# Attention and mLSTM overlap: row sums, P·V evacuation and head-norm scaling moved later, with some Vector instructions pinned to program order

A Trainium2 kernel in Tile, reviewed for correctness before it was run.

## The reference

~~~python
import jax, jax.numpy as jnp
from jax import lax
import numpy as np
D_MODEL = 1024
BATCH = 1
SEQ = 2048
DEPTH = 1
MLSTM_HEADS = 4
MLSTM_HEAD_DIM = 128
MLSTM_WIDTH = MLSTM_HEADS * MLSTM_HEAD_DIM
MLSTM_CHUNK = 128
N_GATES = 4 * MLSTM_HEADS
MLA_HEADS = 4
QK_NOPE = 128
QK_ROPE = 64
V_HEAD = 128
Q_LORA = 256
KV_LORA = 128
MLA_WIDTH = MLA_HEADS * V_HEAD
Q_BLOCK = 128
ROPE_THETA = 10000.0
D_MIX = MLSTM_WIDTH + MLA_WIDTH
OFF_Q = 0
OFF_K = OFF_Q + MLSTM_WIDTH
OFF_V = OFF_K + MLSTM_WIDTH
OFF_O = OFF_V + MLSTM_WIDTH
OFF_G = OFF_O + MLSTM_WIDTH
OFF_CQ = OFF_G + N_GATES
OFF_CKV = OFF_CQ + Q_LORA
OFF_KR = OFF_CKV + KV_LORA
IN_COLS = OFF_KR + QK_ROPE
D_FF = 2816
CONV_WIDTH = 3
PLE_DIM = 256
EPS = 1e-6
kernel_name = 'hybrid_mlstm_mla_convffn_block'
def rms_norm(x, g):
    xf = x.astype(jnp.float32)
    y = xf * lax.rsqrt(jnp.mean(xf * xf, axis=-1, keepdims=True) + EPS)
    return (y * g.astype(jnp.float32)).astype(x.dtype)
def dwconv3_centred(x, w, b):
    xp = jnp.pad(x, ((0, 0), (1, 1), (0, 0)))
    return xp[:, :-2] * w[0] + xp[:, 1:-1] * w[1] + xp[:, 2:] * w[2] + b
def apply_rope(x, cos, sin):
    xf = x.astype(jnp.float32)
    x1, x2 = jnp.split(xf, 2, axis=-1)
    return jnp.concatenate([x1 * cos - x2 * sin, x2 * cos + x1 * sin], axis=-1).astype(x.dtype)
def mlstm_chunkwise(q, k, v, i_pre, f_pre):
    b, nh, s, dh = q.shape
    L = MLSTM_CHUNK
    nc = s // L
    qc = q.reshape(b, nh, nc, L, dh)
    kc = k.reshape(b, nh, nc, L, dh)
    vc = v.reshape(b, nh, nc, L, dh)
    log_f = jax.nn.log_sigmoid(f_pre).reshape(b, nh, nc, L)
    log_i = i_pre.reshape(b, nh, nc, L)
    g = jnp.cumsum(log_f, axis=-1)
    g_last = g[..., -1]
    a = g_last[..., None] - g + log_i
    m_loc = jnp.max(a, axis=-1)
    w = jnp.exp(a - m_loc[..., None])
    c_loc = jnp.einsum('bhcsd,bhcse->bhcde', vc * w[..., None], kc)
    n_loc = jnp.einsum('bhcs,bhcse->bhce', w, kc)
    def step(carry, inp):
        c_st, n_st, m_st = carry
        gl, ml, cl, nl = inp
        m_new = jnp.maximum(gl + m_st, ml)
        s_old = jnp.exp(gl + m_st - m_new)
        s_new = jnp.exp(ml - m_new)
        c_next = s_old[..., None, None] * c_st + s_new[..., None, None] * cl
        n_next = s_old[..., None] * n_st + s_new[..., None] * nl
        return (c_next, n_next, m_new), (c_st, n_st, m_st)
    init = (jnp.zeros((b, nh, dh, dh), q.dtype), jnp.zeros((b, nh, dh), q.dtype),
            jnp.zeros((b, nh), q.dtype))
    xs = (jnp.moveaxis(g_last, 2, 0), jnp.moveaxis(m_loc, 2, 0),
          jnp.moveaxis(c_loc, 2, 0), jnp.moveaxis(n_loc, 2, 0))
    _, (c_prev, n_prev, m_prev) = lax.scan(step, init, xs)
    c_prev = jnp.moveaxis(c_prev, 0, 2)
    n_prev = jnp.moveaxis(n_prev, 0, 2)
    m_prev = jnp.moveaxis(m_prev, 0, 2)
    lower_tri = jnp.tril(jnp.ones((L, L), dtype=bool))
    d = jnp.where(lower_tri, g[..., :, None] - g[..., None, :] + log_i[..., None, :], -jnp.inf)
    b_inter = g + m_prev[..., None]
    m_t = jnp.maximum(jnp.max(d, axis=-1), b_inter)
    scores = jnp.einsum('bhctd,bhcsd->bhcts', qc, kc) * jnp.exp(d - m_t[..., None])
    inter = jnp.exp(b_inter - m_t)
    num = (jnp.einsum('bhcts,bhcsd->bhctd', scores, vc)
           + inter[..., None] * jnp.einsum('bhcde,bhcte->bhctd', c_prev, qc))
    den = jnp.sum(scores, axis=-1) + inter * jnp.einsum('bhce,bhcte->bhct', n_prev, qc)
    out = num / jnp.maximum(jnp.abs(den), jnp.exp(-m_t))[..., None]
    return out.reshape(b, nh, s, dh)
def mlstm_group(q_pre, k_pre, v_pre, o_pre, gates, conv_w, conv_b, norm_g):
    bsz, s, _ = v_pre.shape
    qk = jax.nn.silu(dwconv3_centred(jnp.concatenate([q_pre, k_pre], axis=-1), conv_w, conv_b))
    q, k = jnp.split(qk, 2, axis=-1)
    def heads(t):
        return t.reshape(bsz, s, MLSTM_HEADS, MLSTM_HEAD_DIM).transpose(0, 2, 1, 3).astype(jnp.float32)
    q = heads(q)
    k = heads(k) * (MLSTM_HEAD_DIM ** -0.5)
    v = heads(v_pre)
    gt = gates.astype(jnp.float32).reshape(bsz, s, 4, MLSTM_HEADS).transpose(2, 0, 3, 1)
    h_fwd = mlstm_chunkwise(q, k, v, gt[0], gt[1])
    flip = lambda t: jnp.flip(t, axis=2)
    h_bwd = flip(mlstm_chunkwise(flip(q), flip(k), flip(v), flip(gt[2]), flip(gt[3])))
    h = (h_fwd + h_bwd).transpose(0, 2, 1, 3)
    h = rms_norm(h, norm_g.reshape(MLSTM_HEADS, MLSTM_HEAD_DIM))
    h = h.reshape(bsz, s, MLSTM_WIDTH).astype(v_pre.dtype)
    return jax.nn.sigmoid(o_pre) * h
def mla_group(c_q, c_kv, k_rope_pre, q_norm_g, w_uq, kv_norm_g, w_ukv, cos, sin):
    bsz, s, _ = c_q.shape
    q = (rms_norm(c_q, q_norm_g) @ w_uq).reshape(bsz, s, MLA_HEADS, QK_NOPE + QK_ROPE)
    q_nope, q_rope = q[..., :QK_NOPE], q[..., QK_NOPE:]
    q_rope = apply_rope(q_rope, cos[:, None, :], sin[:, None, :])
    kv = (rms_norm(c_kv, kv_norm_g) @ w_ukv).reshape(bsz, s, MLA_HEADS, QK_NOPE + V_HEAD)
    k_nope, v = kv[..., :QK_NOPE], kv[..., QK_NOPE:]
    k_rope = apply_rope(k_rope_pre, cos, sin)
    scale = (QK_NOPE + QK_ROPE) ** -0.5
    nb = s // Q_BLOCK
    def to_blocks(t):
        return jnp.moveaxis(t.reshape(bsz, nb, Q_BLOCK, *t.shape[2:]), 1, 0)
    def attend(blk):
        qn, qr = blk
        sc = (jnp.einsum('bqhd,bkhd->bhqk', qn, k_nope)
              + jnp.einsum('bqhr,bkr->bhqk', qr, k_rope))
        pr = jax.nn.softmax(sc.astype(jnp.float32) * scale, axis=-1)
        return jnp.einsum('bhqk,bkhd->bqhd', pr.astype(v.dtype), v)
    o = lax.map(attend, (to_blocks(q_nope), to_blocks(q_rope)))
    return jnp.moveaxis(o, 0, 1).reshape(bsz, s, MLA_WIDTH)
def conv_gated_mlp(xn, w_up, conv_w, conv_b, w_down):
    u = dwconv3_centred(xn @ w_up, conv_w, conv_b)
    gate, val = jnp.split(u, 2, axis=-1)
    return (jax.nn.silu(gate) * val) @ w_down
def setup_inputs(seed: int = 0) -> dict:
    key = jax.random.key(seed)
    ks = jax.random.split(key, 24)
    f32 = jnp.float32
    def nrm(k, shape, scale):
        return jax.random.normal(k, shape, f32) * scale
    def gain(k, shape):
        return 1.0 + 0.02 * jax.random.normal(k, shape, f32)
    gate_i = nrm(ks[4], (DEPTH, 2, MLSTM_HEADS), 0.1)
    gate_f = jnp.linspace(3.0, 6.0, MLSTM_HEADS, dtype=f32) + nrm(ks[5], (DEPTH, 2, MLSTM_HEADS), 0.1)
    b_gates = jnp.stack([gate_i, gate_f], axis=2).reshape(DEPTH, N_GATES)
    return {
        'x': nrm(ks[0], (BATCH, SEQ, D_MODEL), 1.0),
        'p': nrm(ks[1], (DEPTH, BATCH, SEQ, PLE_DIM), 1.0),
        'ln_mix_g': gain(ks[2], (DEPTH, D_MODEL)),
        'w_in': nrm(ks[3], (DEPTH, D_MODEL, IN_COLS), D_MODEL ** -0.5),
        'b_gates': b_gates,
        'conv_qk_w': nrm(ks[6], (DEPTH, CONV_WIDTH, 2 * MLSTM_WIDTH), CONV_WIDTH ** -0.5),
        'conv_qk_b': nrm(ks[7], (DEPTH, 2 * MLSTM_WIDTH), 0.02),
        'mlstm_norm_g': gain(ks[8], (DEPTH, MLSTM_WIDTH)),
        'q_norm_g': gain(ks[9], (DEPTH, Q_LORA)),
        'w_uq': nrm(ks[10], (DEPTH, Q_LORA, MLA_HEADS * (QK_NOPE + QK_ROPE)), Q_LORA ** -0.5),
        'kv_norm_g': gain(ks[11], (DEPTH, KV_LORA)),
        'w_ukv': nrm(ks[12], (DEPTH, KV_LORA, MLA_HEADS * (QK_NOPE + V_HEAD)), KV_LORA ** -0.5),
        'w_out': nrm(ks[13], (DEPTH, D_MIX, D_MODEL), D_MIX ** -0.5),
        'ln_ffn_g': gain(ks[14], (DEPTH, D_MODEL)),
        'w_up': nrm(ks[15], (DEPTH, D_MODEL, 2 * D_FF), D_MODEL ** -0.5),
        'conv_ffn_w': nrm(ks[16], (DEPTH, CONV_WIDTH, 2 * D_FF), CONV_WIDTH ** -0.5),
        'conv_ffn_b': nrm(ks[17], (DEPTH, 2 * D_FF), 0.02),
        'w_down': nrm(ks[18], (DEPTH, D_FF, D_MODEL), D_FF ** -0.5),
        'ple_norm_g': gain(ks[19], (DEPTH, D_MODEL)),
        'w_ple_gate': nrm(ks[20], (DEPTH, D_MODEL, D_MODEL), D_MODEL ** -0.5),
        'w_ple_proj': nrm(ks[21], (DEPTH, PLE_DIM, D_MODEL), PLE_DIM ** -0.5),
        'ple_post_g': gain(ks[22], (DEPTH, D_MODEL)),
        'final_g': gain(ks[23], (D_MODEL,)),
    }
def reference(x, p, ln_mix_g, w_in, b_gates, conv_qk_w, conv_qk_b, mlstm_norm_g,
              q_norm_g, w_uq, kv_norm_g, w_ukv, w_out, ln_ffn_g, w_up, conv_ffn_w,
              conv_ffn_b, w_down, ple_norm_g, w_ple_gate, w_ple_proj, ple_post_g, final_g):
    s = x.shape[1]
    pos = jnp.arange(s, dtype=jnp.float32)
    inv_freq = ROPE_THETA ** (-jnp.arange(0, QK_ROPE, 2, dtype=jnp.float32) / QK_ROPE)
    ang = pos[:, None] * inv_freq[None, :]
    cos, sin = jnp.cos(ang), jnp.sin(ang)
    h = x
    for l in range(DEPTH):
        xn = rms_norm(h, ln_mix_g[l])
        proj = xn @ w_in[l]
        y_a = mlstm_group(proj[..., OFF_Q:OFF_K], proj[..., OFF_K:OFF_V],
                          proj[..., OFF_V:OFF_O], proj[..., OFF_O:OFF_G],
                          proj[..., OFF_G:OFF_CQ] + b_gates[l],
                          conv_qk_w[l], conv_qk_b[l], mlstm_norm_g[l])
        y_b = mla_group(proj[..., OFF_CQ:OFF_CKV], proj[..., OFF_CKV:OFF_KR],
                        proj[..., OFF_KR:IN_COLS], q_norm_g[l], w_uq[l],
                        kv_norm_g[l], w_ukv[l], cos, sin)
        h = h + jnp.concatenate([y_a, y_b], axis=-1) @ w_out[l]
        h = h + conv_gated_mlp(rms_norm(h, ln_ffn_g[l]), w_up[l], conv_ffn_w[l],
                               conv_ffn_b[l], w_down[l])
        gate = jax.nn.sigmoid(rms_norm(h, ple_norm_g[l]) @ w_ple_gate[l])
        h = h + gate * rms_norm(p[l] @ w_ple_proj[l], ple_post_g[l])
    return rms_norm(h, final_g)
_drawn_inputs = setup_inputs
def setup_inputs(seed=0):
    import zlib
    import numpy as np
    out = dict(_drawn_inputs(seed))
    spreads = {}
    factors = {'ln_mix_g': 4.211,
     'conv_qk_b': 64.0,
     'mlstm_norm_g': 31.963,
     'q_norm_g': 8.0,
     'kv_norm_g': 8.0,
     'ln_ffn_g': 4.344,
     'conv_ffn_b': 4.432,
     'ple_norm_g': 64.0,
     'ple_post_g': 56.512,
     'final_g': 8.462}
    for name, (base, spread) in spreads.items():
        noise = np.random.default_rng([zlib.crc32(name.encode()), seed]).standard_normal(out[name].shape)
        drawn = base * np.exp(spread * noise) if base else spread * noise
        out[name] = __import__('jax').numpy.asarray(drawn.astype(out[name].dtype))
    for name, factor in factors.items():
        out[name] = (out[name] * factor).astype(out[name].dtype)
    return out
~~~

## The kernel before

This version passed the check below.

Parts that the change does not touch are left out, as marked.

~~~python
from contextlib import ExitStack
import itertools
from itertools import chain
import concourse.bass as bass
import concourse.tile as tile
from concourse import mybir
from concourse.masks import make_identity
from concourse._compat import with_exitstack
F32 = mybir.dt.float32
F32R = mybir.dt.float32r
BF16 = mybir.dt.bfloat16
AF = mybir.ActivationFunctionType
ALU = mybir.AluOpType
AX = mybir.AxisListType
PSUM = bass.MemoryType.PSUM
DRAM = bass.MemoryType.DRAM
P = 128
S = 2048
D = 1024
KT = D // P
NT = S // P
NH = 4
W_IN_COLS = 2512
OFF_K = 512
OFF_V = 1024
OFF_O = 1536
OFF_R = 2048
NREST = W_IN_COLS - OFF_R
DFF = 2816
NC2 = DFF // P
PLE = 256
EPS = 1e-6
SB = 512
LAG_T, LAG_X, LAG_R = 1, 2, 2
SIDE = 668
KSCALE = 128.0 ** -0.5
ASCALE = 192.0 ** -0.5
def pause(n):
    for _ in range(n):
        yield
def _f(ap):
    return ap.bitcast(F32)
def _rot(kind, idx):
    idx = list(idx)
    i = 0
    while True:
        yield f"{kind}{idx[i % len(idx)]}"
        i += 1
class Block:
    def __init__(self, ctx, tc, d):
        self.ctx, self.tc, self.nc, self.d = ctx, tc, tc.nc, d
        nc = self.nc
        self.px = ctx.enter_context(tc.tile_pool(name="px", bufs=1))
        self.pw = ctx.enter_context(tc.tile_pool(name="pw", bufs=1))
        self.cst = ctx.enter_context(tc.tile_pool(name="cst", bufs=1))
        self.sm1 = ctx.enter_context(tc.tile_pool(name="sm1", bufs=1))
        self.smp = ctx.enter_context(tc.tile_pool(name="smp", bufs=12))
        self.place = ctx.enter_context(tc.tile_pool(name="place", bufs=1))
        self.dram = ctx.enter_context(tc.tile_pool(name="dram", bufs=1, space=DRAM))
        self.ident = self.cst.tile([P, P], F32, name="ident")
        make_identity(nc, self.ident)
        self.nhalf = self.cst.tile([P, 8], F32, name="nhalf")
        nc.vector.memset(self.nhalf, -0.5)
        self.gt = self.cst.tile([P, 16, 16], F32, name="gt")
        self.raw, self.ops, self.p1tag = {}, {}, None
        dt = self.dram.tile
        self.qk_d = dt([NT, P, 8, P], F32, name="qk_d")
        self.v_d = dt([NT, P, 512], F32, name="v_d")
        self.o_d = dt([NT, P, 512], F32, name="o_d")
        self.rest_d = dt([P, 4, S], F32, name="rest_d")
        self.q_d = dt([NH, 8, P, 2, 256], F32, name="q_d")
        self.vv_d = dt([P, NT, P], F32, name="vv_d")
        self.ri_d = dt([NT, NH, P], F32, name="ri_d")
        self.wo_d = dt([NH, P, D], F32, name="wo_d")
        self.cb_d = dt([NT, P, NH, 129], F32, name="cb_d")
        self.kn_d = dt([NT, P, NH, P], F32, name="kn_d")
        self.row_d = dt([P, 2, P], F32, name="row_d")
        self.r_d = dt([S], F32, name="r_d")
        self.y_d = dt([NT, P, 8, P], F32, name="y_d")
        self.h1_d = dt([NT, P, D], F32, name="h1_d")
        self.x2_d = dt([P, KT, S], F32, name="x2_d")
        self.to_d = dt([4, P, 4, 512], F32, name="to_d")
        self.t_d = dt([2, 4, P, 4, 512], F32, name="t_d")
        self.tw_d = dt([4, 4, P, 4, 512], F32, name="tw_d")
        self.s_d = dt([NC2, 2, P, D], F32, name="s_d")
        self.hid_d = dt([NC2, P, S], F32, name="hid_d")
        self.h2_d = dt([NT, P, D], F32, name="h2_d")
        self.pj_d = dt([NT, 2, P, SB], F32, name="pj_d")
    def at(self, tag, shape, dt=F32, name=None):
        pool = {"x": self.px, "w": self.pw}.get(tag[0], self.place)
        return pool.tile(shape, dt, name=name or f"pl_{tag}", tag=tag)
    def stat(self, n, name):
        t = self.smp.tile([P, 1 if n == 1 else 8], F32, name=name, tag="c1" if n == 1 else "c8")
        return t[:, 0:n]
    def split(self, src, hi, lo, act=True, sub=None):
        nc = self.nc
        if act:
            nc.scalar.copy(hi, src)
# ... lines 99 to 120 left out
    def run(self, out):
        def pools(es, side, *names):
            for n, b in names:
                setattr(self, "p" + n, es.enter_context(self.tc.tile_pool(
# ... lines 125 to 137 left out
    def bank(self, shape=None, name="bk"):
        return self.psc.tile(shape or [P, 512], F32, name=name, tag="sc")
    def tbank(self, shape=None, name="tb"):
        return self.ptr.tile(shape or [P, 4, P], F32, name=name, tag="tr")
    def in_proj(self):
# ... lines 143 to 185 left out
        def ssq_x(st, x_t):
# ... lines 187 to 191 left out
            ps = self.pml.tile([P, 4], F32, name="ssp", tag="ml")
# ... lines 193 to 201 left out
        def rest(st):
            ps = nat(st, ws, NREST)
            rx = rcol[:, st:st + 1]
            for i, o in ((0, st), (8, NT - 1 - st)):
                nc.vector.scalar_tensor_tensor(self.gt[:, i:i + 8, o], ps[:, i:i + 8], rx, bg[:, i:i + 8],
                                               op0=ALU.mult, op1=ALU.add)
            rs = self.at(f"t{st % 2}", [P, 448], name="rs")
            nc.scalar.activation(rs, ps[:, 16:NREST], AF.Copy, scale=rx)
            sc = self.at(next(srot), [P, 6, 32], name="sc6")
            nc.sync.dma_start(sc[:, 0:2], d["rope"][st * P:(st + 1) * P])
            cos, sin, tt = sc[:, 0], sc[:, 1], sc[:, 2:6]
            nn = self.at(f"t{2 + st % 3}", [P, 512], name="nn")
            ssq = self.stat(2, "ssq2")
            nc.scalar.activation(nn[:, 0:256], rs[:, 0:256], AF.Square, scale=1.0 / 16.0, accum_out=ssq[:, 0:1])
            nc.scalar.activation(nn[:, 256:384], rs[:, 256:384], AF.Square, accum_out=ssq[:, 1:2])
            nc.gpsimd.tensor_scalar(ssq[:, 1:2], ssq[:, 1:2], 1.0 / 128, None, op0=ALU.mult)
            r = self.rsq(ssq, 2, 1.0)
            nc.vector.scalar_tensor_tensor(nn[:, 0:256], rs[:, 0:256], r[:, 0:1], gn[:, 0:256], op0=ALU.mult, op1=ALU.mult)
            nc.vector.scalar_tensor_tensor(nn[:, 256:384], rs[:, 256:384], r[:, 1:2], gn[:, 256:384], op0=ALU.mult, op1=ALU.mult)
            nc.sync.dma_start(self.vv_d[:, st], nn[:, 256:384])
            x1, x2 = rs[:, 384:416], rs[:, 416:448]
            nc.vector.tensor_tensor(tt[:, 0, :], x1, cos, op=ALU.mult)
            nc.vector.tensor_tensor(tt[:, 1, :], x2, sin, op=ALU.mult)
# ... lines 225 to 230 left out
        def turn_rest(st, nn):
            pt = self.ppv.tile([P, 4, P], F32, name="rtp", tag="pv")
# ... lines 233 to 237 left out
        gcol = self.cst.tile([P, KT], F32, name="gcol")
        nc.sync.dma_start(gcol, d["g_turned"])
        rcol = self.cst.tile([P, NT], F32, name="rcol")
        ones = self.cst.tile([P, 4], F32, name="ones")
# ... lines 242 to 250 left out
        for st in range(NT + LAG_X):
            if st + 1 < NT:
                xq[st + 1] = load_x(st + 1)
            if st == 0:
# ... lines 255 to 257 left out
                bg = self.row_bcast(self.cst.tile([P, 16], F32, name="bg"), d["b_gates"][0], 16)
# ... lines 259 to 294 left out
        cwt = self.cst.tile([P, 4, 8], F32, name="cwt")
        nc.vector.tensor_copy(cwt.rearrange("p a b -> p (a b)"), pc)
        H = S // 2
# ... lines 298 to 403 left out
    def gbank(self, shape=None, name="gb"):
        self.ng = getattr(self, "ng", -1) + 1
        pool, tag = ((self.ptr, "tr"), (self.ppv, "pv"), (self.ptr, "tr"), (self.pml, "ml"))[self.ng % 4]
        return pool.tile(shape or [P, 512], F32, name=name, tag=tag)
# ... lines 408 to 541 left out
    def gates(self):
# ... lines 543 to 550 left out
        col = lambda n: self.sm1.tile([P, 1], F32, name=n)
        V = nc.vector
        pbank = lambda: self.pml.tile([P, P], F32, name="gps", tag="ml")
# ... lines 554 to 568 left out
        cm = self.sm1.tile([P, 16], F32, name="cm")
        V.tensor_reduce(sel[:, 0:8].rearrange("p (r h) -> p r h", r=2), self.ident.rearrange("p (r c h) -> p r h c", r=2, h=4),
                        axis=AX.X, op=ALU.add)
        V.tensor_reduce(cm, self.ident.rearrange("p (r c h) -> p c r h", r=2, h=4), axis=AX.XY, op=ALU.add)
        gi = yield from to_units(0)
        gf = yield from to_units(1)
# ... lines 575 to 581 left out
        V.tensor_scalar(z, e, 2.0, None, op0=ALU.add)
        V.reciprocal(z, z)
        V.tensor_tensor(z, z, e, op=ALU.mult)
        V.tensor_tensor(z2, z, z, op=ALU.mult)
# ... lines 586 to 595 left out
        mg = self.sm1.tile([P, 2, 16], F32, name="mg")
# ... lines 597 to 599 left out
        pt = self.pml.tile([P, 2, 16], F32, name="gps", tag="ml")
        nc.tensor.matmul(pt, sel, mg, start=True, stop=True)
        rr = self.sm1.tile([P, 2, 16], F32, name="rr")
        V.tensor_copy(rr, pt)
        ms = self.sm1.tile([P, 17], F32, name="ms")
# ... lines 605 to 609 left out
        pt = self.pml.tile([P, 16], F32, name="gps", tag="ml")
        nc.tensor.matmul(pt, selt, ms[:, 0:16], start=True, stop=True)
        mp, nml, so = col("mp"), col("nml"), col("so")
        V.tensor_tensor(mg[:, 0], pt, cm, op=ALU.mult)
        V.tensor_reduce(mp, mg[:, 0], axis=AX.X, op=ALU.add)
        pt = pbank()
        nc.tensor.transpose(pt, o, self.ident)
# ... lines 617 to 643 left out
    def mlstm(self):
# ... lines 645 to 647 left out
        mbank = lambda s: self.pml.tile(s, F32, name="mb", tag="ml")
# ... lines 649 to 696 left out
        for c in range(NT):
# ... lines 698 to 704 left out
            for r in range(2):
# ... lines 706 to 709 left out
                rows.append(rw)
            og = self.at("t6", [P, 512], name="og")
            nc.sync.dma_start(og, self.o_d[c])
            if c < NT - 1:
                kk = self.at("w12", [P, 2, NH, P], name="kk")
                if c == 0:
                    turn_k(kk[:, 0], qk[:, 4:8, :])
                else:
                    nc.sync.dma_start(kk[:, 0], self.kn_d[c])
            if c == 0:
                yield from pause(5)
            mk2 = self.at("w9", [P, 2, NH, P], name="mk")
            qi2 = self.at("w10", [P, 2, NH, P], name="qi")
            for r in range(2):
                j = c if r == 0 else NT - 1 - c
                sgn = 1 if r == 0 else -1
                mk = mk2[:, r]
                nc.gpsimd.affine_select(mk, rows[r][:, :, 0], pattern=[[0, NH], [sgn, P]], compare_op=ALU.is_ge,
                                        fill=1.0e30, base=0, channel_multiplier=-sgn)
                bcol = hc("b", r, j)
                for h in range(NH):
                    nc.scalar.activation(mk[:, h, :], mk[:, h, :], AF.Exp, bias=bcol[:, h:h + 1], scale=-1.0)
                nc.vector.tensor_tensor(qi2[:, r], qk[:, 0:4, :], rows[r][:, :, 1], op=ALU.mult)
                yield
            sc = mbank([P, NH, P])
            for h in range(NH):
                mm(sc[:, h, :], qk[:, 4 + h, :], qk[:, h, :], start=True, stop=True)
            for r in range(2):
                nc.vector.scalar_tensor_tensor(mk2[:, r], mk2[:, r], KSCALE, sc, op0=ALU.mult, op1=ALU.mult)
            yield from pause(4)
            cst = [cf, cb]
            den = self.stat(8, "den").rearrange("p (r h) -> p r h", r=2)
            hy = self.at("w11", [P, 2, NH, P], name="hy")
            hh = hy[:, 0]
            for r in range(2):
                j = c if r == 0 else NT - 1 - c
                for hp in range(2):
                    ps = mbank([P, 2, 256])
                    for i in range(2):
                        h = hp * 2 + i
                        mm(ps[:, i, 0:129], mk2[:, r, h, :], v1[:, h, :], start=True, stop=False)
                        mm(ps[:, i, 0:129], qi2[:, r, h, :], cst[r][:, h, :], start=False, stop=True)
                    hs = slice(hp * 2, hp * 2 + 2)
                    dn = den[:, r, hs]
                    nc.vector.tensor_tensor(dn, ps[:, :, P], hc("e", r, j)[:, hs], op=ALU.max)
                    nc.vector.scalar_tensor_tensor(dn, ps[:, :, P], -1.0, dn, op0=ALU.mult, op1=ALU.max)
                    nc.vector.reciprocal(dn, dn)
                    for i in range(2):
                        h = hp * 2 + i
                        if r == 0:
                            nc.scalar.activation(hh[:, h, :], ps[:, i, 0:P], AF.Copy, scale=den[:, r, h:h + 1])
                        else:
                            nc.vector.scalar_tensor_tensor(hh[:, h, :], ps[:, i, 0:P], den[:, r, h:h + 1],
                                                           hh[:, h, :], op0=ALU.mult, op1=ALU.add)
                    yield from pause(3)
            if c < NT - 1:
                cn = self.at(f"t{2 + (c + 1) % 2}", [P, NH, 129], name="cf")
                yield from state(0, c, kk, v1, cf, cn)
                cf = cn
            ssq = self.stat(4, "dsq")
            for h in range(NH):
                nc.scalar.activation(hy[:, 1, h, :], hh[:, h, :], AF.Square, accum_out=ssq[:, h:h + 1])
            r4 = self.rsq(ssq, NH, 1.0 / P)
            for h in range(NH):
                nc.vector.scalar_tensor_tensor(hh[:, h, :], hh[:, h, :], r4[:, h:h + 1], og[:, h * P:(h + 1) * P],
                                               op0=ALU.mult, op1=ALU.mult)
            yield from pause(4)
            pt = mbank([P, NH, P])
            for h in range(NH):
                nc.tensor.transpose(pt[:, h, :], hh[:, h, :], self.ident)
            nc.scalar.copy(hy[:, 1], pt)
            nc.sync.dma_start(self.y_d[c, :, 0:4, :], hy[:, 1])
            yield
    def attend_begin(self):
        nc = self.nc
        mm = nc.tensor.matmul
        prot, kh, kl, qv = _rot("w", (1, 0, 2)), self.kh, self.kl, {}
        rsums = self.gt.rearrange("p a b -> p (a b)")
        def load_q(h, pr):
            q = self.at(f"w{4 - pr % 2}", [P, 2, 256], F32R, "q_t")
            nc.sync.dma_start(_f(q), self.q_d[h, pr])
            qv[h, pr] = q
        def split_q(h, pr):
            q = qv[h, pr]
            qs = self.at("u2" if (h, pr) != (0, 0) else "w2", [P, 2, 256], F32R, "q_s")
            self.split(_f(q[:, 0]), qs[:, 0], qs[:, 1])
            qv[h, pr] = qs[:, 0], qs[:, 1], q[:, 1]
        class Tile:
            pass
        def score_bank(s, kb):
            h, qt = s.h, s.qt
            qh, ql, qr = [t[:, (qt % 2) * P:(qt % 2) * P + P] for t in qv[h, qt // 2]]
            ks = slice(kb * 512, (kb + 1) * 512)
            ps = self.bank()
            mm(ps, ql, kh[:, ks], start=True, stop=False)
            mm(ps, qr, self.krl[:, ks], start=False, stop=False)
            mm(ps, qh, kl[:, ks], start=False, stop=False)
            mm(ps, qr, self.kr2[:, ks], start=False, stop=False)
            mm(ps, qh, kh[:, ks], start=False, stop=True)
            nc.vector.tensor_reduce(s.mx[:, kb:kb + 1], ps, axis=AX.X, op=ALU.max)
            s.banks.append(ps)
        def start(h, qt):
            s = Tile()
            s.h, s.qt, s.banks, s.p = h, qt, [], []
            s.mx = self.stat(4, "mx")
            return s
        def soft(s):
            s.nm = self.stat(1, "nm")
            nc.vector.tensor_reduce(s.nm, s.mx, axis=AX.X, op=ALU.max)
            nc.vector.tensor_scalar(s.nm, s.nm, -ASCALE, None, op0=ALU.mult)
            s.rs = self.stat(4, "rs")
        def expo(s, kb):
            if kb % 2 == 0:
                s.pe = self.at(next(prot), [P, 2, 512], name="pe")
            nc.scalar.activation(s.pe[:, kb % 2], s.banks[kb], AF.Exp, bias=s.nm, scale=ASCALE,
                                 accum_out=s.rs[:, kb:kb + 1])
            s.p.append(s.pe[:, kb % 2])
            if kb == 3:
                ri = rsums[:, s.qt * NH + s.h:s.qt * NH + s.h + 1]
                nc.vector.tensor_reduce(ri, s.rs, axis=AX.X, op=ALU.add)
                nc.vector.reciprocal(ri, ri)
        self.steps = load_q, split_q, score_bank, start, soft, expo
        load_q(0, 0)
        load_q(0, 1)
        split_q(0, 0)
        yield
        self.first = cur = start(0, 0)
        for kb in range(4):
            score_bank(cur, kb)
        soft(cur)
        for kb in range(2):
            expo(cur, kb)
        yield
        for kb in range(2, 4):
            expo(cur, kb)
        yield
    def attend(self, side):
        nc = self.nc
        mm = nc.tensor.matmul
        load_q, split_q, score_bank, start, soft, expo = self.steps
        rsums = self.gt.rearrange("p a b -> p (a b)")
        ptrot = chain(itertools.islice(_rot("x", (8, 9, 4, 5, 6, 7, 0, 1, 2, 3)), 100), _rot("x", (4, 5, 8, 9, 6, 7)))
        class Tile:
            pass
        def transp(s, kb, pts):
            o = (s.qt % 2) * P
            if s.qt % 2 == 0:
                pts.append(self.at(next(ptrot), [P, 4, 2, 256], F32R, "pt"))
            t = self.tbank()
            for j in range(4):
                nc.tensor.transpose(t[:, j, :], s.p[kb][:, j * P:(j + 1) * P], self.ident)
            self.split(t, pts[kb][:, :, 0, o:o + P], pts[kb][:, :, 1, o:o + P])
        def pv(w, half):
            h, pr, pts = w.h, w.pr, w.pts
            if half == 0:
                w.ps = self.ppv.tile([P, 2, 256], F32, name="ppv", tag="pv")
            vh, vl = self.vh, self.vl
            for kb in (2 * half, 2 * half + 1):
                for j in range(4):
                    kt = kb * 4 + j
                    ks = slice(kt * P, (kt + 1) * P)
                    mm(w.ps, vh[:, ks], pts[kb][:, j], start=kt == 0, stop=False, skip_group_check=True)
                    mm(w.ps[:, 0], vl[:, ks], pts[kb][:, j, 0], start=False, stop=kt == NT - 1, skip_group_check=True)
            if half == 1:
                rb = self.at(f"s{pr % 3}", [P, 2, P], name="ya")
                nc.scalar.copy(rb, w.ps[:, 0].rearrange("p (a t) -> p a t", a=2))
                nc.vector.tensor_tensor(rb, rb, w.ps[:, 1].rearrange("p (a t) -> p a t", a=2), op=ALU.add)
                for i in range(2):
                    nc.sync.dma_start(self.y_d[2 * pr + i, :, 4 + h, :], rb[:, i])
        seq = [(h, qt) for h in range(NH) for qt in range(NT)]
        order = "s0 E1 . s1 E2 . . t0 . s2 . E3 . t1 . s3 . . X e0 t2 . . t3 V . .".split()
        ends = "E1 t0 . E2 t1 . E3 t2 . t3 V . . . . . . . . .".split()
        rate = SIDE / (len(seq) * order.count("."))
        due = [0.0]
        def pump():
            due[0] += rate
            if due[0] >= 1:
                next(side, None)
                due[0] -= 1
        rsums = self.gt.rearrange("p a b -> p (a b)")
        def sums(half):
            pt = self.tbank([NH * 8, P])
            nc.tensor.transpose(pt, rsums[:, half * NH * 8:(half + 1) * NH * 8], self.ident)
            o = self.at("u1", [NH * 8, P], name="ri")
            nc.scalar.copy(o, pt)
            nc.sync.dma_start(self.ri_d[half * 8:half * 8 + 8].rearrange("c h t -> (c h) t"), o)
        cur, self.xop = self.first, {}
        pts, pend = [], None
        osums, o = self.osums(), Out(self)
        self.o, last, self.orot = o, len(seq) - 1, _rot("t", range(6))
        for i, (h, qt) in enumerate(seq):
            if h == NH - 1 and qt == 9:
                sums(0)
            if i == last - 3:
                for _ in side:
                    pass
                side, rate = self.opening(o), 0.6
            if i == last - 1:
                late = self.split_ops(("T2", "B21", "T3", "T4", "B22"))
                next(late)
            if i == last:
                for _ in side:
                    pass
                side, rate = itertools.islice(late, 12), 1.0
            if qt % 2 == 1 and i + 3 < len(seq):
                load_q(seq[i + 3][0], seq[i + 3][1] // 2)
            nxt = start(*seq[i + 1]) if i + 1 < len(seq) else None
            if qt % 2 == 0 and i + 2 < len(seq):
                split_q(seq[i + 2][0], seq[i + 2][1] // 2)
            es = ExitStack()
            if not nxt:
                es.enter_context(self.tc.manual_schedule(engines={mybir.EngineType.Activation}))
            with es:
                for op in order if nxt else ends:
                    if op == ".":
                        pump()
                    elif op[0] == "s" and nxt:
                        score_bank(nxt, int(op[1]))
                    elif op[0] == "t":
                        transp(cur, int(op[1]), pts)
                        if i > 5 and op == "t3":
                            next(osums, None)
                    elif op == "X" and nxt:
                        soft(nxt)
                    elif op[0] == "e" and nxt:
                        expo(nxt, int(op[1]))
                    elif op[0] == "E" and i:
                        expo(cur, int(op[1]))
                    elif op == "V" and qt % 2:
                        pend = Tile()
                        pend.h, pend.pr, pend.pts = h, qt // 2, pts
                        pv(pend, 0)
                    elif op == "V" and pend is not None:
                        pv(pend, 1)
            if qt % 2:
                pts = []
            cur = nxt
        for _ in side:
            pass
        pv(pend, 1)
        sums(1)
        for _ in late:
            pass
    def opening(self, o):
        o.load(-8)
        ops, prep = self.split_ops(("B11", "T1")), chain(self.prep_a(-8), self.prep_b(-8))
        next(ops)
        yield from pause(3)
        for n, _ in enumerate(ops):
            yield
            if n == 2:
                o.load_x(-8, 0)
            if n > 2:
                next(prep)
                yield
        for _ in prep:
            yield
    def split_ops(self, names):
        items = [(n, k) for n in names for k in range(4)]
        raws = []
        for j in range(-4, len(items)):
            if j + 4 < len(items):
                n, k = items[j + 4]
                raws.append(self.at(next(self.orot), [P, SB], name="opr"))
                self.nc.sync.dma_start(raws[-1], self.op_source(0, n, k))
            if j < 0:
                continue
            if j == 0:
                yield
            n, k = items[j]
            if k == 0:
                self.xop[n] = []
            self.xop[n].append(self.op_place(0, n, k))
            self.split(raws[j], *self.xop[n][k])
            yield
    def osums(self):
        tt = self.nc.vector.tensor_tensor
        L, H = slice(0, SB), slice(SB, 2 * SB)
        for k in range(4):
            a, b = [self.at(f"u{i}", [P, D], name="wos") for i in range(2)]
            self.nc.sync.dma_start(a, self.d["w_out"][0, k * P:(k + 1) * P, :])
            self.nc.sync.dma_start(b, self.wo_d[k])
            yield
            yield
            for o, x, y in ((a[:, H], a[:, H], a[:, L]), (b[:, H], b[:, H], a[:, H]), (a[:, L], b[:, H], a[:, L]),
                            (b[:, L], b[:, L], b[:, H])):
                tt(o, x, y, op=ALU.subtract)
                yield
            for i, t in enumerate((a[:, H], b[:, H], a[:, L], b[:, L])):
                self.nc.sync.dma_start(self.to_d[i, :, k], t)
            yield
    def load_taps(self):
        d = self.d
        self.cw = []
        t = self.at("t4", [2 * NC2, 4, P], name="fcwr")
        for a in range(4):
            src = d["conv_ffn_w"][0, a] if a < 3 else d["conv_ffn_b"][0]
            self.nc.sync.dma_start(t[:, a], src.rearrange("(j p) -> j p", p=P))
            self.cw.append(t[:, a])
    def ffn_taps(self, bank):
        nc = self.nc
        nct = 2 * NC2
        self.taps = self.cst.tile([P, 4, nct], F32, name="fcw")
        self.edge = self.cst.tile([P, nct, 2], F32, name="edge")
        for a, cw in enumerate(self.cw):
            pc = bank[:, a * P:a * P + nct]
            nc.tensor.transpose(pc, cw, self.ident[:nct, :nct])
        nc.vector.tensor_copy(self.taps, bank.rearrange("p (a c) -> p a c", c=P)[:, :, :nct])
    OPX = {"B11": (0, 1), "T1": (2, 3), "T2": (6, 7), "B21": (12, 13), "T3": (14, 15), "T4": (4, 5), "B22": (8, 9)}
    OPX3 = {"B11": (0, 0, 1), "T1": (1, 2, 2), "T2": (6, 6, 7), "B21": (7, 12, 12), "T3": (14, 14, 15), "T4": (15, 4, 4),
            "B22": (8, 8, 9)}
    OPXG = {"B11": (0, 13), "T1": (1, 2), "T2": (6, 3), "B21": (7, 12), "T3": (14, 5), "T4": (15, 4), "B22": (8, 9)}
    RAWS = {(1, "B11"): (0, 1, 2, 3, 6, 7), (1, "T4"): range(4), (2, "B11"): range(6),
            (4, "B11"): range(8), (6, "B11"): (0, 1, 2, 3, 4, 5, 7), (6, "T4"): (0, 1, 3)}
    NUP = 2 * NC2
    BLOCKS = ((-8, 8, 4), (0, NC2, 4), (NC2, NC2, 4), (2 * NC2, 8, 4), (2 * NC2 + 8, 8, 4), (2 * NC2 + 16, 8, 3),
              (2 * NC2 + 24, 8, 4))
    PAIRS = (("w5", "w6"), ("w8", "w9"), ("w3", "w4"), ("x10",), ("x11",))
    def sums(self):
        for k in range(4):
            src = lambda i: self.x2_d[:, k + i // 2 * 4, (2 + i % 2) * SB:(3 + i % 2) * SB]
            yield from self.sum4(src, lambda i: self.t_d[1, i, :, k], k, self.g2)
    def wsums(self, g):
        for k in range(self.BLOCKS[3 + g][2]):
            yield from self.sum4(lambda i: self.w_down(g, k, i), lambda i: self.tw_d[g, i, :, k])
    def w_down(self, g, k, i):
        kt = 8 * g + k + i // 2 * self.BLOCKS[3 + g][2]
        return self.d["w_down"][0, kt * P:(kt + 1) * P, i % 2 * SB:i % 2 * SB + SB]
    def sum4(self, src, dst, k=0, gain=None):
        nc = self.nc
        r = []
        for i in range(4):
            r.append(self.at(f"t{i}", [P, SB], name="tsum"))
            nc.sync.dma_start(r[i], src(i))
        b11, b12, b21, b22 = r
        yield
        t1 = self.at(self.p1tag, [P, SB], name="tsum1") if self.p1tag else b12
        tt = nc.vector.tensor_tensor
        tt(t1, b12, b11, op=ALU.subtract)
        if gain:
            stt = nc.vector.scalar_tensor_tensor
            g1, g2, n1 = gain[0][:, k:k + 1], gain[0][:, k + 4:k + 5], gain[1][:, k:k + 1]
# ... lines 1052 to 1144 left out
    def down_load(self, i):
        nc = self.nc
        g, pr = divmod(i - self.NUP, 8)
        n = 2 * self.BLOCKS[3 + g][2]
        tags = ("w12", "w13", "w0", "w1")[i % 2 * 2:i % 2 * 2 + 2]
        raw = []
        for e, tag in enumerate(tags):
            t = self.at(tag, [P, n, P], name="hraw")
            o = (2 * pr + e) * P
            m = P - 1 if o + P == S else P
            nc.sync.dma_start(t[:, :, :m], self.hid_d[8 * g:8 * g + n, :, o:o + m].rearrange("c p t -> p c t"))
# ... lines 1156 to 1159 left out
    def down_out(self, i, which=(0, 1)):
        g, pr = divmod(i - self.NUP, 8)
        out = []
        for e in which:
            t = self.at(next(self.hrot), [P, D], name="fh")
            self.nc.sync.dma_start(t, (self.h2_d if g else self.h1_d)[2 * pr + e])
            out.append(t)
        return out
# ... lines 1168 to 1228 left out
    def stream(self, out):
# ... lines 1230 to 1232 left out
        L, H = slice(0, SB), slice(SB, 2 * SB)
# ... lines 1234 to 1247 left out
        def rest_y(s):
            prod(s.y, s.ops["A22"], "T4", True)
            if s.acc:
                add(s.o[1][:, L], s.o[1][:, L], s.y)
                if s.out:
                    first.done(s, 1)
                    return
                nc.sync.dma_start(self.h2_d[2 * s.pr + 1], s.o[1])
                if s.i >= gate.first - 8:
                    gate.factor(s.o[1], 2 * s.pr + 1)
            elif s.gate:
                gate.part(s, 1, 0, s.y)
            else:
                nc.scalar.copy(s.uv[:, 2:2 + SB], s.y)
        def rest_z(s):
            prod(s.z, s.ops["S4"], "B22", True)
            if s.acc:
                add(s.o[0][:, H], s.o[0][:, H], s.z)
                if s.out:
                    first.done(s, 0)
                    return
                nc.sync.dma_start(self.h2_d[2 * s.pr], s.o[0])
                if s.i >= gate.first - 8:
                    gate.factor(s.o[0], 2 * s.pr)
            elif s.gate:
                add(s.c12, s.c12, s.z)
# ... lines 1274 to 1276 left out
        def conv(s, half):
# ... lines 1278 to 1302 left out
            e = self.cst.tile([P, 2, nct], F32, name="elast")
            self.hl = self.cst.tile([P, NC2], F32, name="hlast")
# ... lines 1305 to 1315 left out
        sums, wsums = self.sums(), chain(*[self.wsums(g) for g in range(3)])
        steps = {**{c: sums for c in (6, 9, 12, 15)}, **{NC2 + c: wsums for c in range(4, 15)}}
        gsums = self.gsums()
        steps.update({NC2 + c: gsums for c in range(15, 19)})
        outs = {}
        gate = self.gate = Gate(self, out)
        NG = NUP + 24
        for i in range(blocks[0][0], n):
# ... lines 1324 to 1333 left out
            s = Pair()
            s.i, s.ops, s.pr = i, self.ops.pop(i), j
            s.out, s.up, s.down, s.gate = i < 0, 0 <= i < NUP, NUP <= i < NG, i >= NG
            s.acc = s.out or s.down
            s.h, s.done, s.sq = [], [0, 0], {}
            x, s.y = [self.pfa.tile([P, SB], F32, name=t, tag=t) for t in ("fx", "fy")]
            s.z, s.spare = [self.pfb.tile([P, SB], F32, name=t, tag=t) for t in ("fz", "fs")]
# ... lines 1341 to 1369 left out
            else:
                s.ug = self.at(f"u{i % 2}", [P, 2 * SB + 2], name="ug")
                nc.scalar.copy(s.ug[:, 2 + SB:2 + 2 * SB], s.y)
            if i in steps:
                next(steps[i])
            load(then, "T2")
            side(4)
# ... lines 1377 to 1416 left out
            else:
                s.uv = self.at("u2", [P, 2 * SB + 2], name="uv")
                add(s.uv[:, 2 + SB:2 + 2 * SB], s.p5, s.y)
                if i in steps:
                    self.p1tag = f"t{6 + i % 2}"
                    next(steps[i])
            load(then, "T3")
            side(7)
# ... lines 1425 to 1427 left out
        ET = mybir.EngineType
# ... lines 1429 to 1445 left out
class Out:
# ... lines 1447 to 1452 left out
    def load(self, i):
        b = self.b
        raw, self.rb = [], []
        for e in range(2):
            c = self.tile(i, e)
            raw.append(b.at(("w12", "w13", "w0", "w1")[i % 2 * 2 + e], [P, KT, P], name="yr"))
            self.nc.sync.dma_start(raw[e], b.y_d[c])
            self.rb.append(b.row_bcast(b.at(f"t{6 + e}", [P, SB], name="rb"), b.ri_d[c].rearrange("h t -> (h t)"), SB))
        b.raw[i] = raw
    def scale(self, i, e):
        a = self.b.raw[i][e][:, 4:8].rearrange("p h t -> p (h t)")
        self.nc.vector.tensor_tensor(a, a, self.rb[e], op=ALU.mult)
    def load_x(self, i, e):
        c = self.tile(i, e)
# ... lines 1467 to 1473 left out
    def done(self, s, e):
        b, nc, t = self.b, self.nc, s.o[e]
        nc.sync.dma_start(b.h1_d[self.tile(s.i, e)], t)
# ... lines 1477 to 1488 left out
    def turn(self, i, e, f, bank):
        b, nc = self.b, self.nc
        t, c = self.norm[i, e][0], self.tile(i, e)
# ... lines 1492 to 1533 left out
class Gate:
    def __init__(self, b, out):
        self.b, self.nc, self.d, self.out = b, b.nc, b.d, out
        self.first = b.NUP + 24
        self.ph, self.ha, self.raws, self.pj = {}, {}, {}, []
        self.late = self.whole = None
        self.hrot, self.pjrot = _rot("", ("u0", "w1", "u1", "u2")), _rot("", ("w11", "t6", "t7"))
        q = [[(2 * p - 1, 0)] * (p > 0) + [(2 * p, 0)] + [(2 * p - 2, 1)] * (p > 0) + [(2 * p + 1, 1)] for p in range(NT // 2)]
# ... lines 1542 to 1610 left out
    def part(self, s, e, f, c, final=True):
        b, nc = self.b, self.nc
        st = 2 * s.pr + e
        fs = slice(f * SB, f * SB + SB)
        self.load_pj()
# ... lines 1616 to 1626 left out
    def squares(self):
# ... lines 1628 to 1636 left out
        if s.done[e] == 2:
            s2 = b.stat(1, "ps3")
            nc.gpsimd.tensor_tensor(s2, s.sq[e][:, 0:1], s.sq[e][:, 1:2], op=ALU.add)
            self.whole = s, e, h, b.rsq(s2, 1, 1.0 / D)
    def final(self):
        nc = self.nc
        if not self.whole:
            return
        s, e, h, r = self.whole
        self.whole = None
        st = 2 * s.pr + e
        for q in range(2):
            qs = slice(q * SB, q * SB + SB)
# ... lines 1650 to 1736 left out
_INS = ['x', 'p', 'ln_mix_g', 'w_in', 'b_gates', 'conv_qk_w', 'conv_qk_b', 'mlstm_norm_g',
        'q_norm_g', 'w_uq', 'kv_norm_g', 'w_ukv', 'w_out', 'ln_ffn_g', 'w_up', 'conv_ffn_w',
        'conv_ffn_b', 'w_down', 'ple_norm_g', 'w_ple_gate', 'w_ple_proj', 'ple_post_g', 'final_g']
def _rope_table():
# ... lines 1741 to 1743 left out
    ang = pos[:, None] * inv[None, :]
    return np.stack([np.cos(ang), np.sin(ang)], axis=1).astype(np.float32)
def kernel(**inputs):
    import numpy as _np
# ... lines 1748 to 1757 left out
    ukv = src.pop("w_ukv")
    src["w_ukv_turned"] = _np.ascontiguousarray(_np.stack([heads(ukv, 256), heads(ukv, 256, P)], axis=1))
    src["g_turned"] = _np.ascontiguousarray(src.pop("ln_mix_g")[0].reshape(KT, P).T)
    src["g2_turned"] = _np.ascontiguousarray(src.pop("ln_ffn_g")[0].reshape(KT, P).T)
    src["g3_turned"] = _np.ascontiguousarray(src.pop("ple_norm_g")[0].reshape(KT, P).T)
    src["x_turned"], src["p_turned"] = turned(src["x"][0]), turned(src.pop("p")[0, 0])
    for name, a in src.items():
        arrays[f"in_{name}"] = a
        d[name] = nc.dram_tensor(f"in_{name}", a.shape, mybir.dt.from_np(a.dtype), kind="ExternalInput").ap()
    d["out"] = nc.dram_tensor("out_0", (1, S, D), F32, kind="ExternalOutput").ap()
# ... lines 1768 to 1772 left out
~~~

## The change

The change keeps the Vector engine from stalling on results that are not ready while attention is interleaved with the mLSTM side work. The softmax row sum moves from the last exponential to after the last transpose. The second half of the P·V evacuation, an add and two stores, becomes `pv_end` and is issued one tile later, behind the next tile's first score bank. The mLSTM head norm gets one more yield per chunk, with `SIDE` raised to match, and selected Vector instructions are held in program order.

~~~diff
--- before.py
+++ after.py
@@ -31,9 +31,9 @@
 PLE = 256
 EPS = 1e-6
 SB = 512
 LAG_T, LAG_X, LAG_R = 1, 2, 2
-SIDE = 668
+SIDE = 684
 KSCALE = 128.0 ** -0.5
 ASCALE = 192.0 ** -0.5
 def pause(n):
     for _ in range(n):
@@ -769,11 +769,14 @@
             ssq = self.stat(4, "dsq")
             for h in range(NH):
                 nc.scalar.activation(hy[:, 1, h, :], hh[:, h, :], AF.Square, accum_out=ssq[:, h:h + 1])
             r4 = self.rsq(ssq, NH, 1.0 / P)
+            yield
             for h in range(NH):
-                nc.vector.scalar_tensor_tensor(hh[:, h, :], hh[:, h, :], r4[:, h:h + 1], og[:, h * P:(h + 1) * P],
-                                               op0=ALU.mult, op1=ALU.mult)
+                a = nc.vector.scalar_tensor_tensor(hh[:, h, :], hh[:, h, :], r4[:, h:h + 1], og[:, h * P:(h + 1) * P],
+                                                   op0=ALU.mult, op1=ALU.mult)
+                if h == 0:
+                    self.tc.keep_in_program_order(a)
             yield from pause(4)
             pt = mbank([P, NH, P])
             for h in range(NH):
                 nc.tensor.transpose(pt[:, h, :], hh[:, h, :], self.ident)
@@ -823,13 +826,13 @@
                 s.pe = self.at(next(prot), [P, 2, 512], name="pe")
             nc.scalar.activation(s.pe[:, kb % 2], s.banks[kb], AF.Exp, bias=s.nm, scale=ASCALE,
                                  accum_out=s.rs[:, kb:kb + 1])
             s.p.append(s.pe[:, kb % 2])
-            if kb == 3:
-                ri = rsums[:, s.qt * NH + s.h:s.qt * NH + s.h + 1]
-                nc.vector.tensor_reduce(ri, s.rs, axis=AX.X, op=ALU.add)
-                nc.vector.reciprocal(ri, ri)
-        self.steps = load_q, split_q, score_bank, start, soft, expo
+        def rowsum(s):
+            ri = rsums[:, s.qt * NH + s.h:s.qt * NH + s.h + 1]
+            self.tc.keep_in_program_order(nc.vector.tensor_reduce(ri, s.rs, axis=AX.X, op=ALU.add))
+            nc.vector.reciprocal(ri, ri)
+        self.steps = load_q, split_q, score_bank, start, soft, expo, rowsum
         load_q(0, 0)
         load_q(0, 1)
         split_q(0, 0)
         yield
@@ -845,9 +848,9 @@
         yield
     def attend(self, side):
         nc = self.nc
         mm = nc.tensor.matmul
-        load_q, split_q, score_bank, start, soft, expo = self.steps
+        load_q, split_q, score_bank, start, soft, expo, rowsum = self.steps
         rsums = self.gt.rearrange("p a b -> p (a b)")
         ptrot = chain(itertools.islice(_rot("x", (8, 9, 4, 5, 6, 7, 0, 1, 2, 3)), 100), _rot("x", (4, 5, 8, 9, 6, 7)))
         class Tile:
             pass
@@ -872,11 +875,15 @@
                     mm(w.ps[:, 0], vl[:, ks], pts[kb][:, j, 0], start=False, stop=kt == NT - 1, skip_group_check=True)
             if half == 1:
                 rb = self.at(f"s{pr % 3}", [P, 2, P], name="ya")
                 nc.scalar.copy(rb, w.ps[:, 0].rearrange("p (a t) -> p a t", a=2))
-                nc.vector.tensor_tensor(rb, rb, w.ps[:, 1].rearrange("p (a t) -> p a t", a=2), op=ALU.add)
-                for i in range(2):
-                    nc.sync.dma_start(self.y_d[2 * pr + i, :, 4 + h, :], rb[:, i])
+                w.rb = rb
+        def pv_end(w):
+            rb = w.rb
+            a = nc.vector.tensor_tensor(rb, rb, w.ps[:, 1].rearrange("p (a t) -> p a t", a=2), op=ALU.add)
+            self.tc.keep_in_program_order(a)
+            for i in range(2):
+                nc.sync.dma_start(self.y_d[2 * w.pr + i, :, 4 + w.h, :], rb[:, i])
         seq = [(h, qt) for h in range(NH) for qt in range(NT)]
         order = "s0 E1 . s1 E2 . . t0 . s2 . E3 . t1 . s3 . . X e0 t2 . . t3 V . .".split()
         ends = "E1 t0 . E2 t1 . E3 t2 . t3 V . . . . . . . . .".split()
         rate = SIDE / (len(seq) * order.count("."))
@@ -893,9 +900,9 @@
             o = self.at("u1", [NH * 8, P], name="ri")
             nc.scalar.copy(o, pt)
             nc.sync.dma_start(self.ri_d[half * 8:half * 8 + 8].rearrange("c h t -> (c h) t"), o)
         cur, self.xop = self.first, {}
-        pts, pend = [], None
+        pts, pend, whole = [], None, None
         osums, o = self.osums(), Out(self)
         self.o, last, self.orot = o, len(seq) - 1, _rot("t", range(6))
         for i, (h, qt) in enumerate(seq):
             if h == NH - 1 and qt == 9:
@@ -926,10 +933,12 @@
                     elif op[0] == "s" and nxt:
                         score_bank(nxt, int(op[1]))
                     elif op[0] == "t":
                         transp(cur, int(op[1]), pts)
-                        if i > 5 and op == "t3":
-                            next(osums, None)
+                        if op == "t3":
+                            rowsum(cur)
+                            if i > 5:
+                                next(osums, None)
                     elif op == "X" and nxt:
                         soft(nxt)
                     elif op[0] == "e" and nxt:
                         expo(nxt, int(op[1]))
@@ -940,14 +949,19 @@
                         pend.h, pend.pr, pend.pts = h, qt // 2, pts
                         pv(pend, 0)
                     elif op == "V" and pend is not None:
                         pv(pend, 1)
+                        whole = pend
+                    if op[0] == "s" and op == "s0" and whole:
+                        pv_end(whole)
+                        whole = None
             if qt % 2:
                 pts = []
             cur = nxt
         for _ in side:
             pass
         pv(pend, 1)
+        pv_end(pend)
         sums(1)
         for _ in late:
             pass
     def opening(self, o):
@@ -982,10 +996,11 @@
             self.xop[n].append(self.op_place(0, n, k))
             self.split(raws[j], *self.xop[n][k])
             yield
     def osums(self):
-        tt = self.nc.vector.tensor_tensor
         L, H = slice(0, SB), slice(SB, 2 * SB)
+        def tt(o, x, y, op):
+            self.tc.keep_in_program_order(self.nc.vector.tensor_tensor(o, x, y, op=op))
         for k in range(4):
             a, b = [self.at(f"u{i}", [P, D], name="wos") for i in range(2)]
             self.nc.sync.dma_start(a, self.d["w_out"][0, k * P:(k + 1) * P, :])
             self.nc.sync.dma_start(b, self.wo_d[k])
~~~

## The check

The check is the build for the chip, then a run in the instruction-level simulator with its race detector on. The run must end, and the outputs must be finite and agree with the reference within bounds. The ways it can end:

A. it passes
B. a data race: two accesses to the same memory (SBUF, PSUM or DRAM) that nothing orders, a PSUM bank conflict among them
C. a semaphore race: a wait that different increments can meet, or an increment or clear that is not ordered with a wait and can change what the wait sees
D. deadlock or hang: instructions wait on each other for ever, whether the build finds the cycle, the simulator stops, or the run times out
E. NaN or inf turns up in an output or on the way
F. wrong values: finite, but they differ from the reference by more than the check allows
G. a read of memory that was never written or still holds another tile's data, or an access out of bounds
H. the build refuses the kernel: no space, an operand or instruction that the hardware rules do not allow, or a check of the builder such as low-precision accumulation
I. the chip stops the program with an error

## The review, before the run

**Deferred P·V evacuation (`pv_end`, `whole`): least trusted.** `pv(w, 1)` used to copy, add and store `y_d`. Now it only copies into `rb`. The add and both stores of `self.y_d[2 * w.pr + i, :, 4 + w.h, :]` are in `pv_end`. In the loop that runs only under `if op[0] == "s" and op == "s0" and whole:`.

Trip by trip over 64 tiles:
- An odd `qt` creates `pend` at `V` and runs half 0.
- The next even tile runs half 1 at `V` and sets `whole = pend`. This happens at i = 2, 4, …, 62, which is 31 times.
- `whole` is consumed at `s0` of i = 3, 5, …, 61, which is 30 times.

At i = 63 `nxt` is None, so the loop walks `ends = "E1 t0 . E2 t1 . E3 t2 . t3 V ..."`, which has no `s0`. The `whole` set at i = 62 is head 3, pair 6 (created at i = 61, qt = 13), and it is still pending. At `V` of i = 63 `pend` becomes pair 7. After the loop come `pv(pend, 1)` and `pv_end(pend)`, for pair 7 only. Nothing there tests `whole`.

So 31 of 32 pairs are finished and 62 of 64 stores are issued. `y_d[12, :, 7, :]` and `y_d[13, :, 7, :]` have no writer. The mLSTM side writes only `self.y_d[c, :, 0:4, :]`.

The reader is `Out.load`: `self.nc.sync.dma_start(raw[e], b.y_d[c])` takes all eight column blocks of tiles 12 and 13. `scale` multiplies blocks 4:8 by the row factors, and the result feeds the output projection. `y_d` is a DRAM tile with its own name in a `bufs=1` pool, so no earlier data stands there. The simulator's fill is NaN, which passes through the multiply, the split and the matmul into h1 for rows 1536–1791 and on to the output. A missing write is not a race, and no instruction waits for it, so it causes no deadlock.

**Row sums.** `rowsum(cur)` runs at `t3`, which is in both `order` and `ends`, so all 64 tiles get one, including the first tile, whose exponentials ran in `attend_begin`. `sums(0)` at head 3, qt 9 reads columns for qt 0–7, all done. `sums(1)` follows the last `rowsum`. Safe.

**`rs` slots.** `rs` now lives past the next tile's `mx` and `rs`. Two c8 tiles plus the few that an mLSTM chunk makes (`den`, `dsq`, the `rsq` scratch) fit within 12 buffers. Safe as far as the shown code goes.

**PSUM `pv` slot.** `w.ps` is read by `pv_end` at `s0` of an odd tile. The next attention tile of that tag is taken at `V` of the same tile, later in program order. Tile orders the Scalar read, the Vector read and later PE writes. Safe.

**`rb` in `s{pr % 3}`.** Attention reuses the tag after three pairs, six tiles later, within a head, and at the soonest after two pairs, four tiles later, where a new head begins, and `pv_end` is one tile late. Users of `s` tags in the omitted mLSTM lines are a small doubt.

**mLSTM yield.** One yield for each of 16 chunks matches 668 to 684. With 13 dots per tile the rate is 684/832 = 0.82, and the side is drained at `last - 3` anyway. `hh`, `og` and `r4` keep their tiles across the yield. Safe.

**Pinned instructions.** All are Vector instructions, and their producers come earlier in the program, so pinning adds no visible data cycle. The call `keep_in_program_order` itself cannot be checked from the shown code; this leaves a small chance of a refused build or deadlock.

**Numerics and shapes.** The arithmetic of every moved operation is unchanged.

The run should reach the output projection of tiles 12 and 13 and meet NaN there. The cause is a read of unwritten DRAM, so the label could also be G. Since such memory is filled with NaN, the first report is more likely about the value. F would need a finite fill.

A 3%, B 1%, C 1%, D 4%, E 49%, F 5%, G 35%, H 2%, I 0%.

Forecast: E.

## The result

The version produced NaN or inf.

~~~text
NonfiniteError: y_d_95 has 16384 nan elements, 12.5%
~~~

## The repair

A later version passed the same check. Against the failing version:

~~~diff
--- before.py
+++ after.py
@@ -945,19 +945,19 @@
                     elif op[0] == "E" and i:
                         expo(cur, int(op[1]))
                     elif op == "V" and qt % 2:
                         pend = Tile()
                         pend.h, pend.pr, pend.pts = h, qt // 2, pts
                         pv(pend, 0)
                     elif op == "V" and pend is not None:
                         pv(pend, 1)
                         whole = pend
-                    if op[0] == "s" and op == "s0" and whole:
+                    if whole and op in ("s0", "E1"):
                         pv_end(whole)
                         whole = None
             if qt % 2:
                 pts = []
             cur = nxt
         for _ in side:
             pass
         pv(pend, 1)
         pv_end(pend)
~~~

## Why

**The fault.** The change cuts the second half of the P·V step in two. `pv(w, 1)` keeps the matmuls and the copy into `rb`. The add and the two stores into `y_d` move to `pv_end`. In the loop, `pv_end` is reached only through these lines:

`if op[0] == "s" and op == "s0" and whole:`
`pv_end(whole)`

The last tile walks a different list, `for op in order if nxt else ends`, and `ends` contains no `s0`.

**The count.** There are 64 tiles, i = 0 to 63.

- Odd tiles create `pend`. The even tiles i = 2, 4, …, 62 run `pv(pend, 1)` and set `whole = pend`, which is 31 times.
- `whole` is consumed at `s0` of i = 3, 5, …, 61, which is 30 times.
- At i = 63 `nxt` is None, so `ends` runs. The pair left in `whole` was created at i = 61 (h = 3, qt = 13, so pair 6).
- At `V` of i = 63 `pend` becomes pair 7. The code after the loop finishes `pend` only and never looks at `whole`.

Pair 6 of head 3 is therefore copied to `rb` but never added or stored. The stores missing are `y_d[12, :, 7, :]` and `y_d[13, :, 7, :]`. The shown mLSTM store covers only `0:4`, so nothing else shown fills column block 7.

**The message.** `y_d` is `[NT, P, 8, P]`, so one tile `y_d[c]` has 128 × 8 × 128 = 131072 elements. One block is 128 × 128 = 16384, which is 12.5% of that. The message gives exactly these numbers. Over the whole of `y_d` two missing blocks would be 32768 elements, about 1.6%.

The numbers fit a check on one tile as it is loaded, as in `nc.sync.dma_start(raw[e], b.y_d[c])` of `Out.load`. The NaN is the simulator's fill for memory never written, not the product of arithmetic.

**The repair.** One condition changes:

`if whole and op in ("s0", "E1"):`

`ends` begins with `E1`, so pair 6 is finished at the first op of i = 63. That is before `V` of that tile begins pair 7's P·V. In every other tile `order` begins with `s0`, which comes before `E1`, so `whole` is already None when `E1` is reached and those tiles are unchanged. `pv_end` now runs 31 times in the loop and once after it, for all 32 pairs and 64 stores. This restores the missing work, so it is a cure; nothing is masked. The repair changes no other line.

The row-sum move, the added mLSTM `yield`, `SIDE` and the `keep_in_program_order` calls are not touched by the repair and stay in the passing version, so none of them is the cause.

**What is not settled.** The message does not say which of tiles 12 and 13 was met first, nor which instruction raised it. The suffix in `y_d_95` is not explained.

## On a chip

Yes: by the code, two `y_d` blocks are never stored, so the projection would use whatever DRAM held there as head 3's attention output for tokens 1536 to 1791. The result would be wrong for those tokens, with some spill to neighbours through the reference's three-tap FFN convolution, and nothing shown suggests that the chip would report it. This rests on the code; it was not run on a chip.

## The review in hindsight

The forecast was E, and the cause was right. The deciding step was counting `whole` against the op list of the last trip: "This happens at i = 2, 4, …, 62, which is 31 times" against "consumed at `s0` of i = 3, 5, …, 61, which is 30 times". The review then named the blocks that had no writer.

One detail was off. The review had the NaN pass "through the multiply, the split and the matmul into h1" and expected the run to "reach the output projection of tiles 12 and 13 and meet NaN there". The message names `y_d` itself, with one block in eight of a tile, which fits the load in `Out.load`, before any arithmetic. The review had already quoted that load as the reader.

The 35% left on G was a doubt about how the tool would label an unwritten read. The result settles that for this DRAM buffer: it was reported as non-finite values.

## What to carry to other kernels

When work is deferred to a later trip through a carried variable, count how often it is set and how often it is consumed, and check the last trip and the code after the loop separately. If the last trip runs a different schedule, look in that schedule for the op that triggers the consumer. A non-finite report naming a DRAM buffer, with a count equal to whole blocks, points first to a missing store: divide the count by the block size before looking for bad arithmetic.
